# A change to a kernel

A Trainium2 kernel in Tile. Each change is traced through the code before it is run; then its result is given, and at the end why.

## The inputs

From the reference program:

~~~python
D_MODEL = 1024
BATCH = 1
SEQ = 1024
DEPTH = 1
CHUNK = 64
N_ATTN_HEADS = 8
HEAD_DIM = 64
ATTN_WIDTH = N_ATTN_HEADS * HEAD_DIM
CONV_GROUPS = 8
CONV_WIDTH_CH = 512
CONV_K = 3
Q_BLOCK = 128
FFN_HIDDEN = int(math.ceil(8 * D_MODEL / 3 / 256) * 256)
RMS_EPS = 1e-6
_COLS = [ATTN_WIDTH, ATTN_WIDTH, ATTN_WIDTH, N_ATTN_HEADS,
         CONV_WIDTH_CH, CONV_WIDTH_CH, CONV_WIDTH_CH,
         D_MODEL, D_MODEL]
IN_COLS = sum(_COLS)
_SPLITS = list(np.cumsum(_COLS)[:-1])
kernel_name = "hybrid_shortconv_fox_sandwich_block"
_drawn_inputs = setup_inputs
def setup_inputs(seed: int = 0) -> dict:
    key = jax.random.key(seed)
    ks = jax.random.split(key, 12)
    f32 = jnp.float32
    def nrm(k, shape, fan_in):
        return jax.random.normal(k, shape, f32) * (fan_in ** -0.5)
    def gain(k):
        return 1.0 + 0.05 * jax.random.normal(k, (DEPTH, D_MODEL), f32)
    return {
        "x": jax.random.normal(ks[0], (BATCH, SEQ, D_MODEL), f32),
        "norm_mix_pre": gain(ks[1]),
        "norm_mix_post": gain(ks[2]),
        "w_in": nrm(ks[3], (DEPTH, D_MODEL, IN_COLS), D_MODEL),
        "b_f": 2.0 + 0.5 * jax.random.normal(ks[4], (DEPTH, N_ATTN_HEADS), f32),
        "conv_w": nrm(ks[5], (DEPTH, CONV_K, CONV_WIDTH_CH), CONV_K),
        "w_branch": nrm(ks[6], (DEPTH, 2, ATTN_WIDTH, D_MODEL), ATTN_WIDTH),
        "w_out": nrm(ks[7], (DEPTH, D_MODEL, D_MODEL), D_MODEL),
        "norm_ffn_pre": gain(ks[8]),
        "norm_ffn_post": gain(ks[9]),
        "w_gate_up": nrm(ks[10], (DEPTH, D_MODEL, 2 * FFN_HIDDEN), D_MODEL),
        "w_down": nrm(ks[11], (DEPTH, FFN_HIDDEN, D_MODEL), FFN_HIDDEN),
    }
def setup_inputs(seed=0):
    import zlib
    import numpy as np
    out = dict(_drawn_inputs(seed))
    spreads = {}
    factors = {}
    for name, (base, spread) in spreads.items():
        noise = np.random.default_rng([zlib.crc32(name.encode()), seed]).standard_normal(out[name].shape)
        drawn = base * np.exp(spread * noise) if base else spread * noise
        out[name] = __import__('jax').numpy.asarray(drawn.astype(out[name].dtype))
    for name, factor in factors.items():
        out[name] = (out[name] * factor).astype(out[name].dtype)
    return out
~~~

## The kernel

This version passes the check below. Parts that the changes do not touch are left out, as marked.

~~~python
from collections import defaultdict, deque
from contextlib import ExitStack
from types import SimpleNamespace
import concourse.bass as bass
import concourse.tile as tile
from concourse import mybir
from concourse.masks import make_identity, make_upper_triangular
from concourse._compat import with_exitstack
F32 = mybir.dt.float32
F32R = mybir.dt.float32r
AF = mybir.ActivationFunctionType
ALU = mybir.AluOpType
PSUM = bass.MemoryType.PSUM
DRAM = bass.MemoryType.DRAM
P = 128
S = 1024
D = 1024
KT = D // P
ST = S // P
NC = 512
H = 8
# ... lines 22 to 32 left out
VF = AW + H
TAIL = 4
NPRE = 10
B11, B21, B22, T1, T2, T3, T4 = range(7)
@with_exitstack
def block_kernel(
# ... lines 39 to 44 left out
    b_f: bass.AP,
# ... lines 46 to 53 left out
):
    n1, n2 = slice(0, NC), slice(NC, S)
    engines = ("tensor", "vector", "scalar", "gpsimd", "sync")
    strict = [()]
    class InOrder:
        def __init__(self, name):
            self.name, self.engine = name, getattr(bass_nc, name)
        def __getattr__(self, name):
            def call(*args, **kw):
                ins = getattr(self.engine, name)(*args, **kw)
                if self.name in strict[0] and ins is not None:
# ... lines 65 to 77 left out
    def pool(name, bufs=1, side="left", space=None):
        kw = dict(name=name, bufs=bufs)
        if space is not DRAM:
            kw["reuse_waits"] = "tile"
        if space is not None:
# ... lines 83 to 88 left out
    def f32(ap):
        return ap.bitcast(F32)
    def add(o, a, b):
        nc.vector.tensor_tensor(o, a, b, op=ALU.add)
    def sub(o, a, b):
        nc.vector.tensor_tensor(o, a, b, op=ALU.subtract)
    def mul(o, a, b):
        nc.vector.tensor_tensor(o, a, b, op=ALU.mult)
    def copy(o, a):
        nc.scalar.activation(o, a, AF.Copy)
    def split(hi, lo, src):
        copy(hi, src)
        sub(lo, src, f32(hi))
# ... lines 102 to 107 left out
    cpool, _ = pool("const")
    stat, _ = pool("stat", 4, side="right")
    dpool, _ = pool("dram", space=DRAM)
# ... lines 111 to 125 left out
    bf = cpool.tile([P, H], F32, name="bf")
    ff = cpool.tile([P, ST, H], F32, name="ff")
    gcol = cpool.tile([P, KT], F32, name="gcol")
# ... lines 129 to 138 left out
    def bcast_row(row, p, **kw):
        g = p.tile([P, row.shape[-1]], F32, **kw)
        nc.sync.dma_start(g, row.partition_broadcast(P))
        return g
    def st_tile(name, w=1):
        return stat.tile([P, w], F32, tag=name, name=name)
    def rms_scale(ssq, rest=None, tile_=st_tile, w=1, between=None):
        va, sq, r0 = (tile_(n, w) for n in ("va", "sq", "r0"))
        eps = -0.5 * EPS if rest is None else rest[1]
        nc.vector.tensor_scalar(va, ssq, -0.5 / D, eps, op0=ALU.mult, op1=ALU.add)
        if rest is None:
            nc.scalar.activation(sq, va, AF.Sqrt, scale=-2.0)
        else:
            nc.scalar.activation(sq, ssq, AF.Sqrt, scale=1.0 / D, bias=rest[0])
        if between:
            between()
        nc.vector.reciprocal(r0, sq)
        t0, r1 = (tile_(n, w) for n in ("t0", "r1"))
        if w == 1:
            nc.vector.scalar_tensor_tensor(t0, r0, va, r0, op0=ALU.mult, op1=ALU.mult)
        else:
            mul(t0, r0, va)
            mul(t0, t0, r0)
        nc.vector.scalar_tensor_tensor(r1, t0, 1.5, r0, op0=ALU.add, op1=ALU.mult)
        return r1
    zp, z_close = pool("z", side="right")
    def z_tile(name, dt=F32, w=S):
        return zp.tile([P, S], dt, tag="z", name=name, bufs=2)[:, :w]
    h_pool, h_close = pool("h1", side="right")
    def h_pair(name, shape):
        return [h_pool.tile(shape, F32R, name=f"{name}{t}") for t in "hl"]
    hB11 = h_pair("hB11", [P, 4, NC])
    hT12 = h_pair("hT12", [P, 2, 4, NC])
    hB21 = h_pair("hB21", [P, 4, NC])
    hT34 = h_pair("hT34", [P, 2, 4, NC])
    hB22 = h_pair("hB22", [P, 4, NC])
    ax, ax_close = pool("ax", side="right")
    ap, ap_close = pool("a")
    av, av_close = pool("av")
    psa, psa_close = pool("psa", 4, space=PSUM)
    def load_x(st):
        xt = ax.tile([P, D], F32, tag="x", name="xt", bufs=3)
        rows = x2d[st * P : (st + 1) * P, :]
        for c in (n1, n2) if st == 0 else (slice(0, D),):
            nc.sync.dma_start(xt[:, c], rows[:, c])
        return xt
    wrs = []
    def b12_tile():
        return ap.tile([P, NC + P], F32, tag="b12", name="b12", bufs=2)
    def load_wv():
        k = len(wrs)
        if k < 4:
            wr = ax.tile([P, VF], F32, tag="wr", name="wr", bufs=4)
        else:
            wr = b12_tile()[:, :VF] if k < 6 else z_tile("wr", w=VF)
        nc.sync.dma_start(wr, win[k * P : (k + 1) * P, C_V : C_V + VF])
        wrs.append(wr)
    strict[0] = engines
    gm = ax.tile([P, D], F32, name="gm")
# ... lines 198 to 208 stand in the diff
    wvl = av.tile([P, KT, VF], F32R, name="wvl")
    def vs_tile():
        return av.tile([P, VF], F32, tag="vs", name="vs", bufs=2)
    for _ in range(2):
        vs_tile()
    spin = psa.tile([P, 2, NC], F32, tag="pv", name="spin", bufs=2)
    zero = ap.tile([P, 4, P], F32R, tag="b12h", name="zero", bufs=2)
    nc.vector.memset(f32(zero), 0.0)
    sub(mask, tri, ident)
    nc.vector.tensor_scalar(mask, mask, BIG, None, op0=ALU.mult)
    def spins(n):
        for _ in range(n):
            nc.tensor.matmul(
                spin[:, 0, :], zero[:, 0, :], zero.rearrange("p a b -> p (a b)"),
                start=True, stop=True,
            )
# ... lines 225 to 231 stand in the diff
        copy(wvh[:, k, :], wrs[k])
    def wv_low(k):
        sub(wvl[:, k, :], wrs[k], f32(wvh[:, k, :]))
    def norm_sum(st):
        xt = xq.popleft()
        hn = ap.tile([P, D], F32, tag="hn", name="hn", bufs=2)
        ssq = st_tile("ssq")
        nc.scalar.activation(hn, xt, AF.Square, accum_out=ssq)
        return xt, hn, ssq
    def norm_rest(st, xt, hn, rs):
        nc.vector.scalar_tensor_tensor(hn, xt, rs, gm, op0=ALU.mult, op1=ALU.mult)
        if st + 3 < ST:
            xq.append(load_x(st + 3))
        return hn
# ... lines 246 to 256 stand in the diff
            for k in range(4):
# ... lines 258 to 293 stand in the diff
        b12l = ap.tile([P, 4, P], F32R, tag="b12l", name="b12l", bufs=2)
        split(b12h, b12l, tps[0])
        bot = [t[:, :, ss] for t in hB22]
        split(*bot, tps[1])
        copy(b12, tps[0])
        def rest():
            t12, t34 = (
                z_tile(n).rearrange("p (t k s) -> p t k s", t=2, k=4) for n in ("t12", "t34")
            )
            sub(t12[:, 0], b12, hraw[:, 0:4, ss])
            sub(t12[:, 1], tps[1], t12[:, 0])
            sub(t34[:, 0], tps[1], b12)
            sub(t34[:, 1], hraw[:, 4:8, ss], t12[:, 1])
            split(*(t[:, :, :, ss] for t in hT12), t12)
# ... lines 308 to 331 stand in the diff
            src = ops[k // 4]
            for n in range(2):
                cs = slice(n * hv, (n + 1) * hv)
                mm3(
                    pv[:, n, :hv],
                    (src[0][:, k % 4, :], src[1][:, k % 4, :]),
                    (wvh[:, k, cs], wvl[:, k, cs]),
                    k == 0,
                    k == KT - 1,
                )
        v_out(st, pv)
    flast = []
    def v_out(st, pv):
        vs = vs_tile()
        copy(vs.rearrange("p (n c) -> p n c", n=2), pv[:, :, :hv])
        nc.gpsimd.dma_start(v_dram[st * P : (st + 1) * P, :], vs[:, :AW])
        flast.append((st, vs))
        if st:
            for t, x in flast:
                add(ff[:, t, :], x[:, AW:VF], bf)
            flast.clear()
    xt = xq.popleft()
    hn = ap.tile([P, D], F32, tag="hn", name="hn", bufs=2)
    s2, part = st_tile("s2", 2), [st_tile("nm") for _ in range(2)]
    for n, c in enumerate((n1, n2)):
        nc.scalar.activation(hn[:, c], xt[:, c], AF.Square, accum_out=s2[:, n : n + 1])
        if n == 0:
            for o, by in zip(part, (1.0, -0.5)):
                nc.vector.tensor_scalar(
# ... lines 361 to 399 stand in the diff
            hn = norm(st + 2)
        if st + 3 == ST:
            ax_close()
            w0, w0_close = pool("w0", side="right")
            def w0_tile(tag, dt=F32R):
                return w0.tile([P, KT, P], dt, tag=tag, name=tag, bufs=1)
            r0, h0, l0 = w0_tile("r0", F32), w0_tile("h0"), w0_tile("l0")
# ... lines 407 to 413 stand in the diff
    wpool, _ = pool("w")
    def flat(t):
        return t.rearrange("p a b -> p (a b)")
    def kblk(t):
        return t.rearrange("p (a b) -> p a b", b=P)
    def wtile(tag, bufs, dt=F32, shape=(P, KT, P)):
        return wpool.tile(list(shape), dt, tag=tag, name=tag, bufs=bufs)
    def raw_t():
        return wtile("raw", 3)
    def hi_t():
        return wtile("hi", 4, F32R)
    def lo_t():
        return wtile("lo", 3, F32R)
    def s4_t():
        return wtile("s4", 1, F32, (P, 4, P))
    def s4h_t():
        return wtile("s4h", 2, F32R, (P, 4, P))
    def s4l_t():
        return wtile("s4l", 2, F32R, (P, 4, P))
    def kmaj(src):
        return src.rearrange("(k p) m -> p k m", p=P)
    LO, UP = slice(0, 4), slice(4, 8)
    def prep_first(src1, there=None):
        if there is None:
            r1 = raw_t()
            nc.sync.dma_start(r1, kmaj(src1))
            h1, l1 = hi_t(), lo_t()
            split(h1, l1, r1)
        else:
            r1, h1, l1 = there
        return dict(A11=(h1[:, LO], l1[:, LO]), A12=(h1[:, UP], l1[:, UP])), r1
    def rest_steps(src2, r1):
        r2 = raw_t()
        nc.sync.dma_start(r2, kmaj(src2))
        yield
        a11, a12, a21, a22 = r1[:, LO], r1[:, UP], r2[:, LO], r2[:, UP]
        sx = wtile("sx", 1)
        s2, s3 = sx[:, LO], sx[:, UP]
        sub(s3, a11, a21)
        s1 = a21
        add(s1, a21, a22)
        sub(s2, s1, a11)
        s4 = s4_t()
        sub(s4, a12, s2)
        yield
        hx, lx = hi_t(), lo_t()
        split(hx, lx, sx)
        yield
        h2, l2 = hi_t(), lo_t()
        split(h2, l2, r2)
        yield
        h4, l4 = s4h_t(), s4l_t()
        split(h4, l4, s4)
# ... lines 467 to 471 left out
    def prep_rest(src2, r1):
# ... lines 473 to 477 left out
        sub(s3, a11, a21)
        s1 = a21
        add(s1, a21, a22)
        sub(s2, s1, a11)
        hx, lx = hi_t(), lo_t()
        split(hx, lx, sx)
        h2, l2 = hi_t(), lo_t()
        split(h2, l2, r2)
        s4 = s4_t()
        sub(s4, a12, s2)
        h4, l4 = s4h_t(), s4l_t()
        split(h4, l4, s4)
# ... lines 490 to 517 left out
    def strassen_first(w, hb, psp, tmp):
# ... lines 519 to 521 left out
        copy(p1, b1)
        prod(b1, w["A12"], hb[B21], False)
        return b1, p1
    def strassen(w, hb, psp, tmp, p1=None, steps=None):
        def add_(*args):
            if steps is None:
                return add(*args)
            strict[0] = ("vector",)
            add(*args)
            strict[0] = ()
            next(steps)
        b1 = None
        if p1 is None:
# ... lines 535 to 537 left out
            copy(p1, b1)
# ... lines 539 to 545 left out
        if b1 is not None:
# ... lines 547 to 555 left out
    def wo_steps(k):
# ... lines 557 to 564 left out
        strict[0] = ("vector",)
        nc.vector.tensor_copy(h[:, 0], b[:, 1])
        sub(a[:, 0], a[:, 1], a[:, 0])
        sub(a[:, 1], b[:, 1], a[:, 1])
        sub(h[:, 1], b[:, 1], f32(h[:, 0]))
        for t in range(2):
            nc.gpsimd.dma_start(w22_dram[t, k], f32(h[:, t]))
        sub(b[:, 1], b[:, 1], a[:, 0])
        sub(b[:, 0], b[:, 0], b[:, 1])
        strict[0] = ()
        for n, t in enumerate(both):
            yield
            h = flat(w0_tile("h0")).rearrange("p (a b) -> p a b", a=2)
            copy(h, t)
            strict[0] = ("vector",)
            sub(t.bitcast(F32R), t, f32(h))
            strict[0] = ()
# ... lines 582 to 584 left out
    class Pairs:
        def __init__(self, srcs, prep=None):
            self.srcs = deque(srcs)
            self.q = deque()
            self.prep = prep or prep_pair
# ... lines 590 to 595 left out
        def later(self):
# ... lines 597 to 600 left out
            for _ in range(4):
                next(g)
            strict[0] = ("vector",)
            self.q.append(next(g))
            strict[0] = ()
# ... lines 606 to 608 left out
    cs_ = t0_.tile([P, H, ST], F32, name="cs_")
    for _ in range(2):
        t0_.tile([P, 2 * ST], F32, tag="rsum", name="rsum", bufs=2)
# ... lines 612 to 624 left out
    pairs = Pairs([(wcols(a), wcols(b)) for _, _, a, b in jobs[2:]])
    def forget_sums():
        tmp = s4_t().rearrange("p a b -> p (a b)").rearrange("p (n s h) -> n p s h", n=8, s=ST)
# ... lines 628 to 631 left out
        nc.vector.scalar_tensor_tensor(na, ff, -1.0, ff, op0=ALU.mult, op1=ALU.min)
# ... lines 633 to 640 left out
        sub(d1, ea, d1)
        ru = ft("ru")
        nc.vector.reciprocal(ru, u1)
        mul(d1, d1, ru)
        add(ln, ln, d1)
        logf = ft("logf")
        nc.vector.scalar_tensor_tensor(logf, ff, 0.0, ln, op0=ALU.min, op1=ALU.subtract)
        pre = ft("pre")
        nc.gpsimd.memset(pre[:, 0, :], 0.0)
        for st in range(1, ST):
            add(pre[:, st, :], pre[:, st - 1, :], logf[:, st - 1, :])
        return logf, pre
    def forget_store(logf, pre):
        cps = bank(psm, "cps")[:, : ST * H].rearrange("p (s h) -> p s h", s=ST)
# ... lines 655 to 658 left out
        nc.tensor.transpose(ctp[: H * ST, :], cs_.rearrange("p h s -> p (h s)"), ident)
        cT = t_(pp, "so")[: H * ST, :P]
        nc.vector.tensor_copy(cT, ctp[: H * ST, :])
        nc.gpsimd.dma_start(c_dram.rearrange("h (s p) -> (h s) p", p=P), cT)
    def cb_of(j, e, again=False):
        key = j, e, again
        if key not in cbs:
            if j % 2 and not again:
                cbs[key] = t1.tile([P, S], F32, tag="cb", name="cb", bufs=2)
            else:
                cbs[key] = rows4[:, e]
            nc.sync.dma_start(cbs[key], c_dram[2 * j + e].partition_broadcast(P))
# ... lines 671 to 681 left out
    def split_q(j, c):
        qq, (qh, ql, _, _) = qks[j][0], stacks[j]
        nc.scalar.activation(qh[:, c], qq[:, c], AF.Copy, scale=-0.125)
        return lambda: nc.vector.scalar_tensor_tensor(
            ql[:, c], qq[:, c], -0.125, f32(qh[:, c]), op0=ALU.mult, op1=ALU.subtract
        )
    def split_k(j, c):
        _, _, kh, kl = stacks[j]
        copy(kh[:, c], f32(kl[:, c]))
        if c.stop == S:
            return lambda: sub(kl, f32(kl), f32(kh))
    def load_v(j):
        if j:
            t = t1.tile([P, ST, P], F32, tag="v", name="v", bufs=2)
        else:
            t = z_tile("v0").rearrange("p (s c) -> p s c", c=P)
# ... lines 698 to 701 left out
    def qk(j, i):
# ... lines 703 to 705 left out
        sps = [pss.tile([P, 2, NC], F32, tag="S", name="sp", bufs=2) for _ in range(1 + wide)]
        parts = [(0, n // 2), (n // 2, n)] if wide else [(0, n)]
        qi = slice(i * P, (i + 1) * P)
        for b, (k0, k1) in enumerate(parts):
            for x, (q_, k_) in enumerate(((qh, kh), (qh, kl), (ql, kh))):
                for e in range(2):
                    r = slice(e * HD, (e + 1) * HD)
# ... lines 713 to 730 left out
    def p_tile(t, e):
        if (t, e) not in ps_:
            if t == 1:
                ps_[t, e] = flat(wtile("sx", 1) if e else raw_t())
            else:
                ps_[t, e] = (
                    t1.tile([P, S], F32, tag="p", name="pt", bufs=2) if t % 2 else rows4[:, 2 + e]
# ... lines 738 to 760 left out
    def expo(t, i, e):
        c = e * ST + i
        pt = p_cols(t, i, e)
        nc.scalar.activation(
            pt, pt, AF.Exp, bias=nms.pop((t, i, e)), scale=-1.0,
            accum_out=rsums[steps[t][0]][:, c : c + 1],
        )
    def turn_bank(t, e, half, engine):
        n = sum(i + 1 for i in steps[t][1])
        ks = range(4 * half, min(4 * half + 4, n))
        if not ks:
            return
        if (t, e) not in ptTs:
            ptTs[t, e] = (
                t1.tile([P, ST, P], F32, tag="pT", name="ptT", bufs=4)
# ... lines 776 to 778 left out
        if (t, e, half) == (NU - 1, 1, 0):
            tps = kblk(pst.tile([P, NC], F32, tag="mb", name="tps"))
        else:
            tps = pss.tile([P, 4, P], F32, tag="T", name="tps", bufs=2)
        for k in ks:
            nc.tensor.transpose(
                tps[:, k - ks[0], :], ps_[t, e][:, k * P : (k + 1) * P], ident
            )
        o, a = ptTs[t, e][:, ks[0] : ks[-1] + 1, :], tps[:, : len(ks), :]
        def drain():
            if engine == "ACT":
                copy(o, a)
# ... lines 791 to 797 left out
    def step_qk(t):
        j, rows_ = steps[t]
        if j not in rsums:
            rsums[j] = t0_.tile([P, 2 * ST], F32, tag="rsum", name="rsum", bufs=2)
        for i in rows_:
            sps[t, i] = qk(j, i)
    def last_pair(w):
# ... lines 805 to 808 left out
        all_ = slice(0, S)
# ... lines 810 to 812 left out
        copy(c21, ma)
# ... lines 814 to 851 left out
    h1b = [hB11, hB21, hB22]
    for hh, hl in (hT12, hT34):
        h1b += [(hh[:, b], hl[:, b]) for b in range(2)]
    for ij, (kind, j, _, _) in enumerate(jobs):
# ... lines 856 to 859 left out
        if ij < 2:
            if ij == 0:
                strict[0] = ("vector", "scalar", "sync")
                heads = [
                    prep_first(wcols(a), t) for (_, _, a, _), t in zip(jobs, ((r0, h0, l0), None))
# ... lines 865 to 868 left out
                for n, (w, _) in enumerate(heads):
# ... lines 870 to 874 left out
                    copy(p1, b1)
# ... lines 876 to 884 left out
                strict[0] = ()
            (w, r1), (c11, p1, _) = heads[ij], firsts[ij]
# ... lines 887 to 889 left out
            _, c12, c21, c22 = strassen(w, h1b, psm, pp, p1)
# ... lines 891 to 901 left out
        else:
            w = pairs.get()
            psm_close()
            strict[0] = engines
            pss, pss_close = pool("pss", space=PSUM)
            c11, c12, c21, c22 = last_pair(w)
        if kind == "qk":
            so = c11
            if ij > 1:
                so = pp.tile([P, NC], F32, tag="so", name="so")
                copy(so, c11)
            for r, c, t in ((0, n1, so), (0, n2, c12), (1, n1, c21), (1, n2, c22)):
                nc.gpsimd.dma_start(qk_dram[j][r, :, c], t)
        elif kind == "z":
            zt = z_tile("zt")
            mul(zt[:, n1], c21, c11)
            mul(zt[:, n2], c12, c22)
            zts[j] = zt
        elif kind == "gb":
            for m, parts in ((j, (c11, c12)), (j + 1, (c21, c22))):
                zt = zts.pop(m)
                for n in range(2):
                    o = n * NC
                    ot = pp.tile([P, NC], F32, tag="so", name="ot")
                    nc.vector.tensor_scalar(
                        ot, zt[:, o : o + NC], cw[:, 2, m : m + 1], None, op0=ALU.mult
                    )
                    for t in (1, 0):
                        lag = 2 - t
                        c = slice(0 if n else lag, NC)
                        nc.vector.scalar_tensor_tensor(
                            ot[:, c], zt[:, o + c.start - lag : o + NC - lag],
                            cw[:, t, m : m + 1], ot[:, c], op0=ALU.mult, op1=ALU.add,
                        )
                    mul(ot, ot, parts[n])
                    nc.gpsimd.dma_start(ya_dram[m][:, o : o + NC], ot)
        else:
            so = c11
            strict[0] = ()
# ... lines 941 to 945 left out
            for r, c, t in ((0, n1, so), (0, n2, c12), (1, n1, c21), (1, n2, c22)):
# ... lines 947 to 951 left out
    um = um_pool.tile([P, KT, S], F32, name="um")
# ... lines 953 to 956 left out
    def halves_of(n, name="y"):
        return [
            yq.tile([P, 4, NC], F32R, tag=f"y{t}{n}", name=f"{name}{t}{n}", bufs=1) for t in "hl"
# ... lines 960 to 963 left out
    t1, t1_close = pool("att1")
    for _ in range(2):
        t1.tile([P, S], F32, tag="p", name="pt", bufs=2)
    strict[0] = engines
    yas = {}
    def load_ya(n, m):
# ... lines 970 to 972 left out
        for x in range(2):
            nc.sync.dma_start(yr[:, x], ya_dram[m + x][:, (n1, n2)[n]])
            yas[n, m + x] = yr[:, x]
    def halve(hi, lo, src):
        copy(hi, src)
        return lambda: sub(lo, src, f32(hi))
# ... lines 979 to 987 left out
    def load_sg(d):
        for n, ns in enumerate((n1, n2)):
# ... lines 990 to 995 left out
    def branch_a(d, n, psp, tag):
        ns = (n1, n2)[n]
# ... lines 998 to 1002 left out
        for k in range(4):
# ... lines 1004 to 1007 left out
            yield None if k < 3 else lambda: mul(um[:, d, ns], sgs[d, n], ps)
# ... lines 1009 to 1016 left out
    def inverse(j, part=None):
        n = ST if part is None else ST // 2
        o = (part or 0) * n
        invs[j] = st_tile("ri", 2 * ST)[:, : 2 * n].rearrange("p (e i) -> p e i", e=2)
# ... lines 1021 to 1023 left out
    def inverse_rows(j, psp, tag, bufs=1, part=None):
        n = ST if part is None else ST // 2
        o = slice((part or 0) * n * P, ((part or 0) + 1) * n * P)
        tr = psp.tile([P, 4, P], F32, tag=tag, name="tr", bufs=bufs)[: 2 * n, 0, :]
        nc.tensor.transpose(tr, invs[j].rearrange("p e i -> p (e i)"), ident)
        def drain():
            rT = t1.tile([2 * ST, P], F32, tag="rT", name="rT", bufs=2)[: 2 * n]
# ... lines 1031 to 1036 left out
            for e in range(2):
                nc.sync.dma_start(
                    rb[e * HD : (e + 1) * HD, :], ri_dram[j][e, o].partition_broadcast(HD)
                )
            if part is None:
                rbs[j, 0], rbs[j, 1] = rb[:, n1], rb[:, n2]
            else:
                rbs[j, part] = rb
        return drain
    po = [None]
    def pv_pair(t):
        j, rows_ = steps[t]
        k0 = 0
        for i in rows_:
# ... lines 1051 to 1062 left out
            if i % 4 == 0:
                copy(
# ... lines 1065 to 1067 left out
    def divide(j, n):
        ns = (n1, n2)[n]
        mul(yb[:, j, ns], yb[:, j, ns], rbs[j, n])
# ... lines 1071 to 1090 left out
    cuts, at = defaultdict(list), defaultdict(list)
    for j, parts in (
        (1, ((2, "k", n1), (3, "k", n2), (4, "q", n2), (7, "q", n1))),
        (2, ((9, "k", n1), (10, "k", n2), (10, "q", n2), (13, "q", n1))),
        (3, ((14, "k", n1), (15, "q", n1), (16, "k", n2), (17, "q", n2))),
    ):
        cuts[parts[0][0]].append(do(qk_tiles, j))
        for t, what, c in parts:
            cuts[t].append(do(split_q if what == "q" else split_k, j, c))
# ... lines 1100 to 1107 left out
    at[2].append(do(q_load, 1))
    for t, j in ((7, 2), (13, 3)):
        at[t] += [do(load_kv, j), do(q_load, j)]
    for t, n, m in ((2, 0, 0), (3, 0, 2), (3, 1, 0), (7, 1, 2)):
        at[t].append(do(load_ya, n, m))
    for d, t in enumerate((2, 6, 8, 11, 13, 17, 20, 23)):
        at[t].append(do(load_wa, d))
    for d, t in enumerate((3, 6, 10, 11, 15, 17, 21, 24)):
        at[t].append(do(load_sg, d))
    at[18] += [do(cb_of, 3, 0, True), do(cb_of, 3, 1, True)]
    for k in range(4):
        at[19].append(do(load_wb, k))
    rows = {9: (0, None), 14: (1, None), 20: (2, None), 22: (3, 0)}
    for t, (j, part) in rows.items():
        at[t - 1].append(do(inverse, j, part))
        for n in range(2) if part is None else ():
            at[t + 2 + n * (j < 2)].append(do(divide, j, n))
    at[NU].append(do(divide, 3, 0))
    load_kv(1)
    for t in range(2, NU + 2):
        turned = None
# ... lines 1129 to 1133 left out
        if t == NU:
            early = [m for m in (next(fill) for _ in range(units.pop(t))) if m]
        if 6 < t <= NU:
            pv_pair(t - 2)
        if t in rows:
            turned = inverse_rows(rows[t][0], pst, "mb", part=rows[t][1])
# ... lines 1140 to 1149 left out
        if turned:
            turned()
# ... lines 1152 to 1160 left out
        muls = [m for m in (next(fill, None) for _ in range(units.get(t, 0))) if m]
# ... lines 1162 to 1181 left out
        for f in lows + muls + at.pop(t, []):
            f()
    assert not at and not cuts and next(fill, None) is None, (at, cuts)
# ... lines 1185 to 1190 left out
    def yb_split(n, ks):
        ns = (n1, n2)[n]
        for k in ks:
            split(yb2[n][0][:, k, :], yb2[n][1][:, k, :], yb[:, k, ns])
    for m in branch_a(KT - 1, 0, psm, "mm"):
        pass
    for n in range(2):
        nc.scalar.activation(sgs[KT - 1, n], sgs[KT - 1, n], AF.Sigmoid)
    m()
    yb2 = [halves_of(0)]
    for m in branch_a(KT - 2, 1, psm, "mm"):
# ... lines 1202 to 1204 left out
    for m in branch_a(KT - 1, 1, psm, "mm"):
# ... lines 1206 to 1211 left out
    strict[0] = ()
    yb_close()
    wo_pool, wo_close = pool("wo", side="right")
    def wide_op(p, name, n=1):
        shape = [P, 4, NC] if n == 1 else [P, n, 4, NC]
        return [p.tile(shape, F32R, tag=f"{name}{t}", name=f"{name}{t}", bufs=1) for t in "hl"]
# ... lines 1218 to 1233 left out
    def um_of(p):
        s0, s1 = (slice((2 * p + t) * P, (2 * p + t + 1) * P) for t in range(2))
        return um[:, :, s0], um[:, :, s1]
    def halves(hi, lo, src):
        copy(hi, src)
        return lambda: sub(lo, src, f32(hi))
# ... lines 1240 to 1245 left out
    def um_sums(p):
        a1, a2 = um_of(p)
        sx = wtile("sx", 1)
        sub(sx[:, UP], a1[:, LO], a2[:, LO])
        add(a2[:, LO], a2[:, LO], a2[:, UP])
        sub(sx[:, LO], a2[:, LO], a1[:, LO])
# ... lines 1252 to 1261 left out
    def um_4(p, sx):
        s4 = s4_t()
        sub(s4, um_of(p)[0][:, UP], sx[:, LO])
        h4, l4 = s4h_t(), s4l_t()
        return dict(S4=(h4, l4)), halves(h4, l4, s4)
    def from_raw():
        return tuple(raw_t().bitcast(F32R) for _ in range(2))
    ops0 = {}
    def um_ops0():
        w, low = um_first(0, from_raw)
        low()
        ops0.update(w)
        sx = um_sums(0)
        w, low = um_x(sx, lambda: (raw_t().bitcast(F32R), lo_t()))
# ... lines 1276 to 1280 left out
        return low, low2, low4
    for n in range(2):
        ns = slice(n * NC, (n + 1) * NC)
        for d in range(KT):
            ds_ = slice(d * P, (d + 1) * P)
            sg = sg_tile()
            nc.sync.dma_start(sg, sg_dram[d][1, :, ns])
            if d == KT - 1:
                strict[0] = ("scalar",)
                nc.scalar.activation(sg, sg, AF.Sigmoid)
                strict[0] = ()
# ... lines 1292 to 1298 left out
            mul(sg, sg, ps)
            add(um[:, d, ns], um[:, d, ns], sg)
            if n == 0 and d < 4:
                op, half = (w11, w21)[d // 2], slice(d % 2 * 2, d % 2 * 2 + 2)
                split(
                    op[0][:, half], op[1][:, half],
                    load_wo(d * 2, n1),
# ... lines 1306 to 1322 left out
    nc.sync.dma_start(gcol, norm_ffn_pre[0].rearrange("(k p) -> p k", p=P))
    strict[0] = engines
    nc.scalar.activation(warm, ones[:, 0:1], AF.Sqrt)
    for low in lows:
        low()
    class Rows:
        def __init__(self, p):
            self.p = p
            self.s2 = es_tile("s2", 4)
            self.c, self.hn = {}, {}
# ... lines 1333 to 1338 left out
        def scale(self, between=None):
            ssq = es_tile("ssq")
            add(ssq, self.s2[:, 0:2], self.s2[:, 2:4])
            self.rs = rms_scale(ssq, None, es_tile, 2, between)
        def load_g(self):
            self.gpo = flat(raw_t() if self.p < 3 else wtile("sx", 1))
            nc.sync.dma_start(self.gpo, norm_mix_post[0].partition_broadcast(P))
# ... lines 1346 to 1348 left out
        def load_x(self, tiles):
            self.x = tiles
            for t, x in enumerate(tiles):
                nc.sync.dma_start(x, kblk(x2d[self.rows(t), :]))
        def rows(self, t):
            return slice((2 * self.p + t) * P, (2 * self.p + t + 1) * P)
        def residual(self, *ts):
            if 0 in ts:
                self.x2 = [z_tile("x2") for _ in range(2)]
            for t in ts:
                for n, ns in enumerate((n1, n2)):
                    nc.vector.scalar_tensor_tensor(
                        self.x2[t][:, ns], self.c[t, n], self.rs[:, t : t + 1],
                        self.gpo[:, ns], op0=ALU.mult, op1=ALU.mult,
                    )
                    if self.x[t] is None:
# ... lines 1365 to 1367 left out
                if self.x[t] is not None:
                    add(kblk(self.x2[t]), kblk(self.x2[t]), self.x[t])
        def squares(self, *ts):
            if not self.hn:
                self.ssq = es_tile("ssq")
            for t in ts:
                nc.gpsimd.dma_start(x2_dram[self.rows(t), :], self.x2[t])
                self.hn[t] = flat(raw_t())
                nc.scalar.activation(
                    self.hn[t], self.x2[t], AF.Square, accum_out=self.ssq[:, t : t + 1]
                )
        def normed(self, between=None):
            rs = self.rs = rms_scale(self.ssq, None, es_tile, 2, between)
            return lambda: [
                nc.scalar.activation(self.hn[t], self.x2[t], AF.Copy, scale=rs[:, t : t + 1])
                for t in range(2)
            ]
        def turn(self):
            both = slice(2 * self.p * P, (2 * self.p + 2) * P)
            for q in range(4):
                tp = psm.tile([P, 2, 2 * P], F32, tag="mm", name="tp")
                for k in range(2):
                    for t in range(2):
                        nc.tensor.transpose(
                            tp[:, k, t * P : (t + 1) * P],
                            self.hn[t][:, (2 * q + k) * P : (2 * q + k + 1) * P], ident,
                        )
                for k in range(2):
                    kt = 2 * q + k
                    nc.scalar.activation(
                        um[:, kt, both], tp[:, k, :], AF.Copy, scale=gcol[:, kt : kt + 1]
                    )
# ... lines 1400 to 1402 left out
    def f_load(f):
        if f in (5, 6):
            fw[f] = [(s4h_t if f == 5 else s4l_t)() for _ in range(2)]
# ... lines 1406 to 1412 left out
    def f_halves(f):
        r = fw[f]
        h, l = hi_t(), lo_t()
        if f in (5, 6):
            lows = [halves(h[:, c], l[:, c], f32(x)) for c, x in zip((LO, UP), r)]
            low = lambda: [x() for x in lows]
        else:
            low = halves(h, l, r)
        fw[f] = dict(A11=(h[:, LO], l[:, LO]), A12=(h[:, UP], l[:, UP]))
        return low
    def f_a(f):
# ... lines 1424 to 1426 left out
        copy(p1, b1)
        nc.gpsimd.dma_start(pre_dram[f][0], p1)
        fw[f]["b1"] = b1
    def f_b(f):
# ... lines 1431 to 1433 left out
        copy(c11, w["b1"])
# ... lines 1435 to 1438 left out
    def hb_split(n):
        op = wide_op(wo_pool, ("w11", "w21")[n])
        hb.append(op)
        lows = [
            halves(*(t[:, k : k + 2] for t in op), um[:, 4 * n + k : 4 * n + k + 2, n1])
            for k in (0, 2)
        ]
        def low():
            for x in lows:
                x()
        return low
    w = ops0
    prev = None
    for p in range(4):
# ... lines 1453 to 1457 left out
        copy(p1, b1)
# ... lines 1459 to 1485 left out
        if not more:
            here.load_x([
                wo_pool.tile([P, 2 * KT, 2 * P], F32, tag=f"w12{t}", name="xt", bufs=1)[:, :KT, :P]
                for t in "hl"
# ... lines 1490 to 1521 left out
        here.scale()
        if prev:
            prev.turn()
# ... lines 1525 to 1530 left out
    def h2_sums(sl):
        a = slice(sl * P, (sl + 1) * P)
        b = slice(NC + sl * P, NC + (sl + 1) * P)
# ... lines 1534 to 1536 left out
        sub(u[:, 0], b12, b11)
        sub(u[:, 1], b22, u[:, 0])
# ... lines 1539 to 1544 left out
        for x in ((b22, b12), (b21, u[:, 1])):
            ws.append(t_(fp, "c22").rearrange("p (k s) -> p k s", k=4))
            sub(ws[-1], *x)
        yield
        late = [halves(*(t[:, :, a] for t in op), w) for op, w in zip((h3, h4), ws)]
        for low in lows:
            low()
        yield
        for low in late:
            low()
# ... lines 1555 to 1584 left out
    prev.turn()
# ... lines 1586 to 1626 left out
    strict[0] = ()
# ... lines 1628 to 1632 left out
    def y_sums(k):
        y1, y2 = y_slot(2 * k), y_slot(2 * k + 1)
        u = um[:, 4 * (k % 2) + 2 : 4 * (k % 2) + 4, :].rearrange("p a (b c) -> p (a b) c", b=2)
        ops = dict(A11=y1[:, n1], A12=y2[:, n1], A22=y2[:, n2])
        ops |= {f"S{n + 1}": u[:, n] for n in range(4)}
        add(ops["S1"], y1[:, n2], ops["A22"])
        sub(ops["S3"], ops["A11"], y1[:, n2])
        sub(ops["S2"], ops["S1"], ops["A11"])
        sub(ops["S4"], ops["A12"], ops["S2"])
        for o, t in ops.items():
            nc.gpsimd.dma_start(a_dram[o][k // 2][k % 2], t)
    rest = Pairs([f_src(f) for f in range(NPRE)], prep_rest_alone)
    whole = Pairs([f_src(f) for f in range(NPRE, NF)])
    for f in range(NF):
        if f < NPRE:
            g1 = z_tile("c11")
            p1 = t_(fp, "c21") if f else g1[:, n2]
            g1 = g1[:, n1]
            nc.gpsimd.dma_start(p1, pre_dram[f][0])
            nc.gpsimd.dma_start(g1, pre_dram[f][1])
            strict[0] = ("vector",) if f == 1 else ()
            w = rest.get(1 + (f > 0))
            strict[0] = ("vector",) if f == 0 else ()
            _, g2, u1_, u2 = strassen(w, hb, psm, fp, p1, None if f else rest.later())
            strict[0] = ()
# ... lines 1658 to 1663 left out
        for g, u, ns in ((g1, u1_, n1), (g2, u2, n2)):
            sg = sgs[:, ns]
            strict[0] = ("scalar",) if f == 0 else ()
            nc.scalar.activation(sg, g, AF.Silu)
            strict[0] = ()
            mul(yf[:, ns], sg, u)
        if f % 2:
            y_sums(f // 2)
        if f == NF - 2:
            ra, rb = pairs_of(raw_t()), pairs_of(raw_t())
            nc.sync.dma_start(ra, a_dram["A11"][0].rearrange("k p c -> p k c"))
            nc.sync.dma_start(rb, wd[0][:, 0:2, n1])
            down0 = [(pairs_of(hi_t()), pairs_of(lo_t())) for _ in range(2)]
            split(*down0[0], ra)
            split(*down0[1], rb)
# ... lines 1679 to 1683 left out
    for _ in range(4):
# ... lines 1685 to 1689 left out
    count = {"raw": 0, "ops": 1}
# ... lines 1691 to 1693 left out
    def g_tile(tag, bufs, dt=F32):
        return gp.tile([P, 2, NC], dt, tag=tag, name=tag, bufs=bufs)
    def d_raw():
        count["raw"] += 1
        n = count["raw"]
        return pairs_of(raw_t()) if n < 3 or n % 2 else g_tile("graw", 4)
    def d_ops():
        n = count["ops"] % SETS
        count["ops"] += 1
# ... lines 1703 to 1711 left out
    def load_w(h, cols, g, t=None):
        t = cut(d_raw() if t is None else t, g)
        nc.sync.dma_start(t, wd[h][:, 2 * g : min(2 * g + 2, NK), cols])
        return t
    def moving(o, g):
        k, l = cut(tk[g], g), cut(tl[g], g)
        if o == "B11":
            load_w(0, n1, g, k)
            return k, None
        if o == "B21":
            w = load_w(1, n1, g)
            def then():
                if g == 0:
                    load_w(0, n1, g, k)
                sub(k, load_w(0, n2, g), k)
            return w, then
        if o == "T1":
            def then():
                load_w(1, n2, g, l)
                sub(k, l, k)
            return k, then
        if o == "B22":
            def then():
                load_w(0, n1, g, l)
                sub(l, k, l)
            return l, then
        if o == "T2":
            return k, lambda: sub(k, load_w(1, n1, g), k)
        return l if o == "T3" else k, None
    def prep_down(a, b, g):
# ... lines 1742 to 1747 left out
        ha, hb_ = (tuple(cut(t, g) for t in x) for x in (ha, hb_))
        split(*ha, ra)
        split(*hb_, rb)
        if then is not None:
# ... lines 1752 to 1763 left out
    def banks():
        return [bank(psm, "pd") for _ in range(4)]
    def down(acc, ops, k, sl, start, stop, first):
        (ah, al), (bh, bl) = ops
        ss = slice(sl * P, (sl + 1) * P)
        kw = {} if first else dict(skip_group_check=True)
        mm3(
            acc[sl], (ah[:, k, ss], al[:, k, ss]), (bh[:, k, :], bl[:, k, :]),
            start, stop, **kw,
        )
    def product(acc, first, done, tail=1, between=None):
        for g in range(NG - tail):
            ops = get_down()
            for k in range(min(2, NK - 2 * g)):
                for sl in range(4):
                    at = 2 * g + k
                    down(acc, ops, k, sl, first and at == 0, at == NK - 1, first)
            if between and g < 4:
                between(g)
        if between:
            for g in range(NG - tail, 4):
                between(g)
        late = [(g, get_down()) for g in range(NG - tail, NG)]
        for sl in range(4):
            for g, ops in late:
                for k in range(min(2, NK - 2 * g)):
                    down(acc, ops, k, sl, False, 2 * g + k == NK - 1, first)
            done(sl)
    def quarter(slot):
        return [um[:, slot + sl // 2, (sl % 2) * NC : (sl % 2 + 1) * NC] for sl in range(4)]
# ... lines 1794 to 1796 left out
    sums = {n: wide(f"sum_{n}") for n in ("c11", "c12", "c22", "c21", "both", "rest", "half")}
    pad(gp, 72, "pad_g")
    def sq_scale(o, c, key, sl):
        junk = gp.tile([P, NC], F32, tag="junk", name="junk", bufs=2)
        nc.scalar.activation(junk, c, AF.Square, accum_out=sums[key][:, sl : sl + 1])
        mul(o, c, gfo[:, n1 if key in ("c11", "c21") else n2])
# ... lines 1803 to 1806 left out
    def finish(tile_, xt, rs, parts):
        for ns, c in parts:
            nc.vector.scalar_tensor_tensor(c, c, rs, xt[:, ns], op0=ALU.mult, op1=ALU.add)
            nc.sync.dma_start(o2d[tile_ * P : (tile_ + 1) * P, ns], c)
    rs0, xts0 = [], []
    def rows_0(sl):
        if sl == 0:
# ... lines 1814 to 1817 left out
            rs0.append(rms_scale(sums["both"], None, wide, 4))
        finish(sl, xts0[sl], rs0[0][:, sl : sl + 1], ((n1, c11[sl]), (n2, c12[sl])))
# ... lines 1820 to 1841 left out
    product(
        zb, False, to(c12, copy, zb),
        between=lambda sl: sq_scale(c11[sl], c11[sl], "c11", sl),
    )
    product(xb, False, to(c12, add, c12, xb))
    product(xb, False, to(c22, add, c22, xb), between=rows_0)
# ... lines 1848 to 1882 left out
~~~

## The check

Each version is built for the chip and then run in the instruction-level simulator with its race detector on. The run must end, and the outputs must be finite and agree with the reference within bounds. A version can fail by a data race, a semaphore race, a deadlock, NaN or inf, wrong values, a read of memory that it has not written, or a refusal by the build. The simulator fills memory that was never written with NaN and refuses most reads of bytes that still belong to an earlier tile. Tile gives a tile its slot at its first write; tiles of one tag take their slots in the order in which the code first writes them, while other ready work may be reordered; a deadlock over slots is found when the kernel is built. The race detector takes semaphore waits and drains, with what follows from them, as order. Queue order serves between TensorE's matmuls and transposes, except in the row-tile case below; on another engine it does not order a compute instruction's write after an earlier compute instruction's read, whatever the distance. It also counts as data races, when nothing orders them, two engines on one PSUM bank and 32-partition quadrant, reads included; two matmuls from different row tiles of one tiling mode into one bank and quadrant; and two Pool instructions in which different Q7 cores both read or both write the same 16 partitions, the cores being counted from each operand's start partition. A wait on an engine's compute instruction covers its earlier compute instructions. Most reads of SBUF or PSUM bytes last written under another tensor's name are refused, padding included.

## Change 1, to the kernel above

~~~diff
--- before.py
+++ after.py
@@ -198,11 +198,11 @@
     g8 = gm[:KT, :P]
     xq = deque([load_x(0)])
     nc.sync.dma_start(g8, norm_mix_pre[0].rearrange("(k p) -> k p", p=P))
-    for _ in range(2):
+    xq.append(load_x(1))
+    for k in range(8):
         load_wv()
-    xq.append(load_x(1))
-    for _ in range(6):
-        load_wv()
+        if k == 4:
+            xq.append(load_x(2))
     warm = st_tile("warm")
     nc.scalar.activation(warm, ones[:, 0:1], AF.Sqrt)
     wvh = av.tile([P, KT, VF], F32R, name="wvh")
@@ -225,7 +225,6 @@
     spins(7)
     gps = psa.tile([P, 4, P], F32, tag="mm", name="gps")[:, 0, :KT]
     nc.tensor.transpose(gps, g8, ident[:KT, :KT])
-    xq.append(load_x(2))
     nc.sync.dma_start(gm, norm_mix_pre[0].partition_broadcast(P))
     spins(4)
     def wv_high(k):
@@ -246,11 +245,7 @@
     def norm(st):
         xt, hn, ssq = norm_sum(st)
         return norm_rest(st, xt, hn, rms_scale(ssq))
-    hraw = None
-    def turn(st, hn):
-        nonlocal hraw
-        sl = st % 4
-        ss = slice(sl * P, (sl + 1) * P)
+    def turned(hn):
         tps = []
         for q in range(2):
             tp = psa.tile([P, 4, P], F32, tag="mm", name="tp")
@@ -258,36 +253,35 @@
                 kt = 4 * q + k
                 nc.tensor.transpose(tp[:, k, :], hn[:, kt * P : (kt + 1) * P], ident)
             tps.append(tp)
+        return tps
+    hraw = av.tile([P, KT, NC], F32, name="hraw")
+    class Scaled:
+        def __init__(self, st):
+            self.ss = slice(st * P, (st + 1) * P)
+            self.ops = [tuple(t[:, :, self.ss] for t in b) for b in (hB11, hB21)]
+        def raw(self, q):
+            return hraw[:, 4 * q : 4 * q + 4, self.ss]
+        def turn(self, hn):
+            self.tps = turned(hn)
+        def scale(self, q):
+            g = gcol[:, 4 * q : 4 * q + 4].unsqueeze(2).broadcast_to([P, 4, P])
+            mul(self.raw(q), self.tps[q], g)
+        def high(self, q):
+            copy(self.ops[q][0], self.raw(q))
+        def low(self, q):
+            sub(self.ops[q][1], self.raw(q), f32(self.ops[q][0]))
+    def turn(st, hn):
+        ss = slice(st % 4 * P, (st % 4 + 1) * P)
+        tps = turned(hn)
         if st < 4:
-            if hraw is None:
-                hraw = av.tile([P, KT, NC], F32, name="hraw")
             ops = []
             for q, hb_ in enumerate((hB11, hB21)):
                 hh, hl = (t[:, :, ss] for t in hb_)
-                if st > 1:
-                    split(hh, hl, tps[q])
-                else:
-                    g = [gcol[:, k : k + 1] for k in range(4 * q, 4 * q + 4)]
-                    for k in range(4):
-                        nc.scalar.activation(hh[:, k, :], tps[q][:, k, :], AF.Identity, scale=g[k])
-                    if st == 0:
-                        wv_low(q)
-                    for k in range(4):
-                        nc.vector.scalar_tensor_tensor(
-                            hl[:, k, :], tps[q][:, k, :], g[k], f32(hh[:, k, :]),
-                            op0=ALU.mult, op1=ALU.subtract,
-                        )
+                split(hh, hl, tps[q])
                 ops.append((hh, hl))
             def rest():
                 for q in range(2):
-                    if st > 1:
-                        copy(hraw[:, 4 * q : 4 * q + 4, ss], tps[q])
-                    else:
-                        for k in range(4 * q, 4 * q + 4):
-                            nc.scalar.activation(
-                                hraw[:, k, ss], tps[q][:, k % 4, :], AF.Identity,
-                                scale=gcol[:, k : k + 1],
-                            )
+                    copy(hraw[:, 4 * q : 4 * q + 4, ss], tps[q])
             return ops, rest
         b12 = b12_tile()[:, :NC].rearrange("p (a b) -> p a b", b=P)
         b12h = ap.tile([P, 4, P], F32R, tag="b12h", name="b12h", bufs=2)
@@ -308,24 +302,20 @@
             split(*(t[:, :, :, ss] for t in hT34), t34)
         return [(b12h, b12l), bot], rest
     hv = VF // 2
-    def v_parts(ops, at):
-        pv = psa.tile([P, 2, NC], F32, tag="pv", name="pv", bufs=2)
-        def part(k, a, w):
-            for n in range(2):
-                nc.tensor.matmul(
-                    pv[:, n, :hv], ops[k // 4][a][:, k % 4, :],
-                    w[:, k, n * hv : (n + 1) * hv],
-                    start=k == 0 and w is wvh and a == 0, stop=k == KT - 1 and w is wvl,
-                )
-        for k in range(KT):
-            part(k, 0, wvh)
-            part(k, 1, wvh)
-            if k:
-                part(k - 1, 0, wvl)
-            if k in at:
-                at[k]()
-        part(KT - 1, 0, wvl)
-        return pv
+    class Parts:
+        def __init__(self, ops):
+            self.ops, self.seen = ops, 0
+            self.pv = psa.tile([P, 2, NC], F32, tag="pv", name="pv", bufs=2)
+        def run(self, what, *ks):
+            a, w = {"hh": (0, wvh), "lh": (1, wvh), "hl": (0, wvl)}[what]
+            for k in ks:
+                self.seen += 1
+                for n in range(2):
+                    nc.tensor.matmul(
+                        self.pv[:, n, :hv], self.ops[k // 4][a][:, k % 4, :],
+                        w[:, k, n * hv : (n + 1) * hv],
+                        start=self.seen == 1, stop=self.seen == 3 * KT,
+                    )
     def v_tile(st, ops):
         pv = psa.tile([P, 2, NC], F32, tag="pv", name="pv", bufs=2)
         for k in range(KT):
@@ -361,39 +351,98 @@
                     o, s2[:, 0:1], by / D, by * EPS, op0=ALU.mult, op1=ALU.add
                 )
     rs0 = rms_scale(s2[:, 1:2], part)
-    nc.vector.tensor_copy(gcol, gps)
-    wv_high(0)
     nc.vector.tensor_scalar(hn[:, n1], xt[:, n1], rs0, None, op0=ALU.mult)
     nc.scalar.activation(hn[:, n2], xt[:, n2], AF.Identity, scale=rs0)
+    nc.vector.tensor_copy(gcol, gps)
     xq.append(load_x(3))
+    t0, t1 = Scaled(0), Scaled(1)
+    t0.turn(hn)
+    spins(4)
+    xt1, hn1, ssq1 = norm_sum(1)
+    wv_high(0)
+    t0.scale(0)
+    t0.high(0)
+    def between():
+        t0.scale(1)
+        t0.low(0)
+    rs1 = rms_scale(ssq1, between=between)
+    v0, v1 = Parts(t0.ops), Parts(t1.ops)
+    v0.run("hh", 0)
+    v0.run("lh", 0)
     wv_high(1)
-    cur = turn(0, hn)
-    xt1, hn1, ssq1 = norm_sum(1)
-    for k in (2, 3):
-        wv_high(k)
-    rs1 = rms_scale(ssq1, between=lambda: wv_low(2))
+    v0.run("hh", 1)
+    v0.run("lh", 1)
+    t0.high(1)
+    nc.vector.tensor_scalar(hn1[:, n1], xt1[:, n1], rs1, None, op0=ALU.mult)
+    nc.scalar.activation(hn1[:, n2], xt1[:, n2], AF.Identity, scale=rs1)
+    xq.append(load_x(4))
+    t1.turn(hn1)
+    wv_low(0)
+    wv_high(2)
+    v0.run("hh", 2)
+    v0.run("lh", 2)
+    v0.run("hl", 0)
+    wv_high(3)
+    t0.low(1)
+    v0.run("hh", 3)
+    v0.run("lh", 3)
     wv_high(4)
-    nc.scalar.activation(hn1, xt1, AF.Identity, scale=rs1)
-    xq.append(load_x(4))
-    for k in range(5, KT):
-        wv_high(k)
-    for k in range(3, KT):
-        wv_low(k)
-    for st in range(ST):
+    t1.scale(0)
+    t1.high(0)
+    wv_low(1)
+    v0.run("hh", 4)
+    v0.run("lh", 4)
+    v0.run("hl", 1)
+    wv_high(5)
+    t1.low(0)
+    t1.scale(1)
+    v1.run("hh", *range(4))
+    v1.run("lh", *range(4))
+    wv_high(6)
+    wv_low(2)
+    t1.high(1)
+    v1.run("hl", 0, 1)
+    t1.low(1)
+    wv_high(7)
+    wv_low(3)
+    for k in (2,):
+        v0.run("hl", k)
+        v1.run("hl", k)
+    v0.run("hh", 5)
+    v0.run("lh", 5)
+    xt2, hn, ssq2 = norm_sum(2)
+    v0.run("hl", 3)
+    v1.run("hl", 3)
+    wv_low(4)
+    v0.run("hh", 6)
+    v0.run("lh", 6)
+    rs2 = rms_scale(ssq2, between=lambda: wv_low(5))
+    v1.run("hh", 4)
+    v1.run("lh", 4)
+    v1.run("hh", 5)
+    v1.run("lh", 5)
+    norm_rest(2, xt2, hn, rs2)
+    v0.run("hl", 4)
+    v1.run("hl", 4)
+    wv_low(6)
+    v0.run("hh", 7)
+    v0.run("lh", 7)
+    wv_low(7)
+    v0.run("hl", 5, 6, 7)
+    sum3 = norm_sum(3)
+    v_out(0, v0.pv)
+    v1.run("hh", 6, 7)
+    v1.run("lh", 6, 7)
+    cur = turn(2, hn)
+    v1.run("hl", 5, 6, 7)
+    strict[0] = ("vector", "scalar", "gpsimd")
+    hn = norm_rest(3, *sum3[:2], rms_scale(sum3[2]))
+    v_out(1, v1.pv)
+    cur[1]()
+    nc.gpsimd.dma_start(bf, b_f[0].partition_broadcast(P))
+    strict[0] = ()
+    for st in range(2, ST):
         ops, rest = cur
-        if st == 0:
-            def second():
-                nonlocal cur
-                cur = turn(1, hn1)
-            pv0 = v_parts(ops, {4: second})
-            strict[0] = ("vector", "scalar", "gpsimd")
-            sum2 = norm_sum(2)
-            rest()
-            hn = norm_rest(2, *sum2[:2], rms_scale(sum2[2]))
-            v_out(0, pv0)
-            nc.gpsimd.dma_start(bf, b_f[0].partition_broadcast(P))
-            strict[0] = ()
-            continue
         if st + 1 < ST:
             cur = turn(st + 1, hn)
         if st + 2 < ST:
@@ -407,7 +456,8 @@
             nc.sync.dma_start(r0, win[:, C_Q : C_Q + P].rearrange("(k p) m -> p k m", p=P))
             split(h0, l0, r0)
         v_tile(st, ops)
-        rest()
+        if st > 2:
+            rest()
     av_close()
     ap_close()
     psa_close()
~~~

### Trace

1. Hunks, in order.
- Hunk 1: sync loads become x0, g8, x1, `wr` 0 to 4, x2, `wr` 5 to 7. Tags `x` (3 slots), `wr` (4), `b12` (2), `z` (2).
- Hunk 2: drops the old place of `xq.append(load_x(2))`.
- Hunk 3: `turned(hn)` is taken out of `turn`; `hraw` is made eagerly; class `Scaled` evacuates PSUM to `hraw` with `mul` by broadcast `gcol`, then splits into hB11 and hB21.
- Hunk 4: `v_parts` becomes class `Parts`, using `pv` tiles, `seen`, `start` and `stop`.
- Hunk 5: tiles 0 and 1 are hand-interleaved; the `v_out` calls and the `bf` DMA are re-sequenced; the loop starts at 2.
- Hunk 6: `rest()` runs only for `st > 2`.

2. Hunk 1, slots. Can the third x load wait on something later? x0, x1 and x2 take the three `x` slots freely. `load_x(3)` reuses x0's slot and is issued after both `hn` halves have read `xt`. `load_x(4)` reuses x1's and follows the two `hn1` writes. `norm_rest(2)` loads x5 into x2's slot after its own last read of x2, and `norm_rest(3)` loads x6. The queue pops 0, 1, 2, 3 in turn, so `xq` is never empty. `wr` 0 to 3 use their own slots, 4 and 5 use `b12`, 6 and 7 use `z`; each has a first tenancy here. `turn(4)` is the first later user of `b12`, after all `wv_high` and `wv_low` calls. This closes.

3. Hunk 3, PSUM. `mm` tiles are [P,4,P] fp32, 2 KiB, one bank, four slots; `pv` is two banks, two slots: eight banks. `gps` takes mm slot 0, `t0.turn` slots 1 and 2, `t1.turn` slot 3 and then the slot of `gps`. Is `gps` free by then? Its reader `nc.vector.tensor_copy(gcol, gps)` comes before `t0.turn(hn)`. `turn(2, hn)` needs the two `t0` tiles, read by `t0.scale(0)` and by `t0.scale(1)` inside `between`, both much earlier. `turn(3)` needs `t1`'s, read by `t1.scale(0)` and `t1.scale(1)`. No cycle shows.

4. `mul(self.raw(q), self.tps[q], g)` is a VectorE op with one PSUM tensor and one SBUF broadcast, written to SBUF fp32. The Trainium skill's PSUM page allows at most one PSUM tensor input, which this keeps. Shapes are [P,4,P] three times. `gcol` is written before `t0.scale(0)`. Slices: `hraw[:, 0:4, 0:128]` for t0 and `128:256` for t1, inside NC = 512. `high` writes hi, then `low` subtracts hi from raw; both name bytes already written.

5. Hunk 4, `pv` slots. `spin` holds one, `v0.pv` the other, and `v1.pv` the slot of `spin`. The last `spins(4)` is before either, and `v1`'s first matmul is later on the same engine. `v_tile(2)` needs `v0.pv`, read by `copy` in `v_out(0, v0.pv)`; `v_tile(3)` needs `v1.pv`, read in `v_out(1, v1.pv)`.

6. `Parts` counts, by hand. v0: hh 0,1,2,3,4,5,6,7; lh the same; hl 0,1,2,3,4 and 5,6,7: 24 = 3*KT, so `stop` falls on hl 7. v1: hh 0-3, 4, 5, 6-7; lh the same; hl 0-1, 2, 3, 4, 5-7: 24, the last being hl 7. `seen` is raised once for both `n`, so each bank gets `start` on its first matmul; the two banks are separate, so no bits of the other group are cleared.

7. Does every matmul follow the writes it reads? v0 hh 4 reads hB21, written by `t0.high(1)` after hh 1. v0 lh 4 reads `t0.low(1)`, placed before hh 3. v0 hl 0 follows `wv_low(0)`, hl 1 `wv_low(1)`. v1 lh 0-3 follows `t1.low(0)`; v1 hh 4 follows `t1.high(1)`, and lh 4 `t1.low(1)`. hl 2 follows `wv_low(2)`, hl 3 `wv_low(3)`, hl 4 `wv_low(4)`, hl 5 `wv_low(5)` in `between`, hl 6 and 7 their lows. hh 5, 6 and 7 follow `wv_high(5)` to `wv_high(7)`. All closed.

8. `hn` slots (2): tile 0, `hn1`, tile 2 after `t0.turn`, tile 3 after `t1.turn`. `norm_sum(2)` and `norm_sum(3)` come later than those transposes. Stat tags have 4 slots, and `rs1`, `rs2` and the two `part` tiles are consumed within that reach.

9. Hunk 5, the tail. In order: `v_out(0, v0.pv)`; `v_out(1, v1.pv)`; `cur[1]()`; `nc.gpsimd.dma_start(bf, b_f[0].partition_broadcast(P))`. What does `v_out` read? `flast.append((st, vs))`, then `if st:` with `add(ff[:, t, :], x[:, AW:VF], bf)`. With st = 0 only the append happens. With st = 1 the list holds tiles 0 and 1, and both adds read `bf`.

10. Who writes `bf` before that? The tile is `bf = cpool.tile([P, H], F32, name="bf")`. The printed writer is the DMA alone. Before the change the order was `v_out(0, pv0)`, the DMA, `continue`, and only then `v_tile(1, ops)` with `v_out(1, ...)`; the deferral through `flast` let the first add wait for st = 1, after the DMA. Now `v_out(1)` is called before the DMA is traced. Tile takes dependencies from trace order, so the adds get no read-after-write edge to that DMA; the DMA would instead be a later write after their reads. In addition, `strict[0]` holds vector, scalar and gpsimd in order there, and nothing moves the DMA forward.

11. Could an omitted line write `bf`? Lines 129 to 138 are left out, but the passing code needed the DMA ahead of `v_out(1)` and the change keeps that one load. On the printed lines, `bf` has no first write, hence not even a slot, at the two adds. Adds for st = 2 to 7 come after the DMA and are sound; rows 0 and 1 of `ff` are not.

12. Remaining places. `cur[1]()` does tile 2's `hraw` copies, and hunk 6 then skips `rest()` at st = 2, so it runs once. The loop at st = 2 uses `cur` from `turn(2)` and `hn` of tile 3. The names `t0`, `t1` and `turned` are rebound later only after their last use here. `turn(4)` needs all `hraw` columns, and tiles 0 to 3 fill them.

13. Weighing. Slots, banks, group counts and operand orders hold. The one fault is certain on every schedule: two VectorE adds read `bf` before any write of it. The first symptom is a read of never-written memory. Forecast: failure by a read of unwritten memory.

Verdict before the run: it reads memory that it has not written, or goes out of bounds (chance of passing: 4 in 100).

### Result

The version read memory that it had not written, or went out of bounds.

~~~text
RuntimeError: Attempt to read data for sbuf tensor bf_142 (id: 7) accessed memory that's uninitialized
~~~

## Trying a fix

Step 10 found this fault. The message's `bf_142` is the tile `bf`, read uninitialized by the adds in `v_out(1, v1.pv)`. The DMA into `bf` has to be traced before that call; only the call order needs mending.

~~~diff
--- before.py
+++ after.py
@@ -438,7 +438,7 @@
     strict[0] = ("vector", "scalar", "gpsimd")
     hn = norm_rest(3, *sum3[:2], rms_scale(sum3[2]))
+    nc.gpsimd.dma_start(bf, b_f[0].partition_broadcast(P))
     v_out(1, v1.pv)
     cur[1]()
-    nc.gpsimd.dma_start(bf, b_f[0].partition_broadcast(P))
     strict[0] = ()
     for st in range(2, ST):
~~~

With the DMA traced first, both adds for st = 1 wait for its data, and later adds do too. The load needs no result of `v_out(1, v1.pv)`, so the GpSimd order brings no cycle, and no tile or byte is added. The remaining risk is a second fault in the hand-interleaved part, which the early stop may have hidden; the slots, counts and operand orders recounted there make that unlikely. Chance of passing: 88 in 100.

The patched version passed the check.

The run confirms that tracing the DMA ahead of `v_out(1, v1.pv)` removes the fault and that no second fault was hidden behind it; the patched version was not run on a chip. The patch cures: both adds now wait for the load. It gives up no part of the change, all of whose hunks ran together. Directly after `v_out(0, v0.pv)` would serve as well.

## Why change 1 failed

The deciding rule comes from Tile's tracing, and the check's refusal agrees with it: dependencies follow the traced order, so a consumer traced before its producer gets no wait on it.

In the earlier kernel the loop itself protected the adds: its st = 0 branch traced the load before `continue`, and tile 1's `v_out` came in the next iteration.

A chip would be harmed as well (not run): the code makes rows 0 and 1 of `ff` add whatever bytes lay in `bf`.

The trace in hindsight. The forecast was right, and by the real cause. Step 10 decided it, resting on step 9's reading of the `flast` deferral.

Step 12 says "The names `t0`, `t1` and `turned` are rebound later"; printed lines rebind `t1` and `turned`, but none rebinds this `t0`, since the one in `rms_scale` is local. The same step says that `turn(4)` needs all `hraw` columns, but it reads only the 128 columns of its `ss`, those of tile 0. Step 1 numbers six hunks where the diff prints seven, because it joins the third and fourth. The conclusions are unaffected. The other counts hold on recount: eight PSUM banks, and 24 matmuls per bank for each of v0 and v1.

Step 11 rested on lines 129 to 138, left out; the message settles that doubt, as no earlier line had filled `bf`. The patched version keeps the slots, banks, group counts and operand orders that steps 2 to 8 closed, and it passed.

To carry over. When a loop iteration is unrolled or its calls reordered, check that each read, a deferred one included (here the `flast` adds), is traced after the write it needs, because a write traced after its reader gives that reader no wait.
